# A change to a kernel

A Trainium2 kernel in Tile. Each change is traced through the code before it is run; then its result is given, and at the end why.

## The inputs

From the reference program:

~~~python
D_MODEL = 2048
BATCH = 1
SEQ = 256
DEPTH = 1
N_MIXERS = 4
MEM_LEN = 256
RMS_EPS = 1e-6
NEG = -1e30
BIG = 1e30
SSD_EXPAND = 2
SSD_D_INNER = SSD_EXPAND * D_MODEL
SSD_HEAD_DIM = 64
SSD_N_HEADS = SSD_D_INNER // SSD_HEAD_DIM
SSD_N_GROUPS = 8
SSD_HPG = SSD_N_HEADS // SSD_N_GROUPS
SSD_D_STATE = 128
SSD_CONV = 4
SSD_CHUNK = 128
SSD_CONV_DIM = SSD_D_INNER + 2 * SSD_N_GROUPS * SSD_D_STATE
SSD_IN_DIM = SSD_D_INNER + SSD_CONV_DIM + SSD_N_HEADS
NSA_HEAD_DIM = 128
NSA_N_HEADS = D_MODEL // NSA_HEAD_DIM
NSA_KV_GROUPS = 4
NSA_HPG = NSA_N_HEADS // NSA_KV_GROUPS
NSA_KV_DIM = NSA_KV_GROUPS * NSA_HEAD_DIM
NSA_CMP_BLOCK = 32
NSA_CMP_STRIDE = 16
NSA_CMP_HIDDEN = 256
NSA_SLC_BLOCK = 64
NSA_TOPK = 16
NSA_N_LOCAL = 2
NSA_WINDOW = 512
NSA_Q_BLOCK = 64
NSA_WIN_Q_BLOCK = 128
NSA_IN_DIM = NSA_N_HEADS * NSA_HEAD_DIM + 6 * NSA_KV_DIM + 3 * NSA_N_HEADS
SGU_CHUNK = 128
SGU_WIDTH = 2 * D_MODEL
SGU_GROUPS = 8
SGU_GROUP_DIM = SGU_WIDTH // SGU_GROUPS
XA_HEADS = 4
~~~

The reference program's inputs, by name, type and shape:

~~~text
x: float32 [1, 256, 2048]
mem: float32 [1, 256, 2048]
norm_pre: float32 [1, 3, 2048]
norm_post: float32 [1, 3, 2048]
norm_mem: float32 [1, 2048]
ssd_w_in: float32 [1, 2048, 10304]
ssd_conv_w: float32 [1, 4, 6144]
ssd_conv_b: float32 [1, 6144]
ssd_dt_bias: float32 [1, 64]
ssd_a_log: float32 [1, 64]
ssd_d: float32 [1, 64]
ssd_norm_g: float32 [1, 4096]
ssd_w_out: float32 [1, 4096, 2048]
nsa_w_in: float32 [0, 2048, 5168]
nsa_cmp_pos: float32 [0, 2, 32, 128]
nsa_cmp_w1: float32 [0, 2, 4096, 256]
nsa_cmp_w2: float32 [0, 2, 256, 128]
nsa_w_out: float32 [0, 2048, 2048]
sgu_w_in: float32 [0, 2048, 8192]
sgu_b_in: float32 [0, 8192]
sgu_ln_g: float32 [0, 4096]
sgu_w_spatial: float32 [0, 8, 128, 128]
sgu_b_spatial: float32 [0, 8, 128]
sgu_w_out: float32 [0, 4096, 2048]
pool_w_in: float32 [0, 2048, 2048]
pool_w_group: float32 [0, 4, 512, 512]
pool_scale: float32 [0, 4, 512]
pool_w_out: float32 [0, 2048, 2048]
xa_w_q: float32 [1, 2048, 512]
xa_w_kv: float32 [1, 2048, 1024]
xa_w_o: float32 [1, 512, 2048]
ffn_w_up: float32 [1, 2048, 11264]
ffn_conv_w: float32 [1, 3, 11264]
ffn_conv_b: float32 [1, 11264]
ffn_w_down: float32 [1, 5632, 2048]
~~~

## The kernel

This version passes the check below. Parts that the changes do not touch are left out, as marked.

~~~python
from contextlib import ExitStack
import concourse.bass as bass
import concourse.tile as tile
from concourse import mybir
from concourse._compat import with_exitstack
F32 = mybir.dt.float32
FR = mybir.dt.float32r
I32 = mybir.dt.int32
AF = mybir.ActivationFunctionType
OP = mybir.AluOpType
T = 256
DM = 2048
KD = DM // 128
DI = 4096
NH = 64
NG = 8
NP = DI // 128
XH = 4
# ... lines 19 to 30 left out
RAW_BUFS, SPLIT_BUFS = 3, 5
class Slot:
    def __init__(self):
        self.lanes, self.pe, self.early, self.late, self.tail, self.opener = [], {}, [], [], [], None
@with_exitstack
def hybrid_layer_kernel(ctx, tc, xT, memT, pvd, alog, w_dt, w_in, w_kv, w_q, w_out, w_o, w_up, w_dn, out):
    nc = tc.nc
    V, S, P, PE = nc.vector, nc.scalar, nc.gpsimd, nc.tensor
    consts = ctx.enter_context(tc.tile_pool(name="consts", bufs=1))
    rawp = ctx.enter_context(tc.tile_pool(name="raw", bufs=RAW_BUFS))
    splitp = ctx.enter_context(tc.tile_pool(name="split", bufs=SPLIT_BUFS))
    psum = ctx.enter_context(tc.tile_pool(name="psum", bufs=1, space=bass.MemoryType.PSUM))
    dram = ctx.enter_context(tc.tile_pool(name="dram", bufs=1, space=bass.MemoryType.DRAM))
    ctx.enter_context(tc.manual_schedule())
    pv = consts.tile([128, PVN], F32, name="pv")
# ... lines 46 to 53 stand in the diff
    after = consts.tile([128, 128], F32, name="after")
    fold = consts.tile([128, 64], F32, name="fold")
    ones = consts.tile([128, 1], F32, name="ones")
    mhalf = consts.tile([128, 2], F32, name="mhalf")
    ry = consts.tile([128, 2], F32, name="ry")
    def col(name, j):
        return pv[:, PV[name] + j:PV[name] + j + 1]
    chunks, hi_t, lo_t, raw_t = [], {}, {}, {}
    state = {"dma": 0, "hi": 0, "lo": 0, "limit": 0}
# ... lines 63 to 72 stand in the diff
            state["dma"] += 1
    def span(c, h):
# ... lines 75 to 82 stand in the diff
                lo = splitp.tile([128, 1024], FR, name="lo")
                hi_t[c, 0], lo_t[c, 0] = hi, lo
                r = raw_t[c][:, :1024].rearrange("p (k n) -> p k n", n=64)
                for t, q in ((hi, 0), (lo, 8)):
                    S.activation(t.rearrange("p (k a n) -> p k a n", a=2, n=64)[:, :, 0], r[:, q:q + 8], AF.Copy)
            return
        a, b = span(c, h)
        hi_t[c, h] = splitp.tile([128, 1024], FR, name="hi")
# ... lines 91 to 100 stand in the diff
                for t, q in ((hi_t[c, 0], 0), (lo_t[c, 0], 8)):
                    t4 = t.rearrange("p (k a n) -> p k a n", a=2, n=64)
                    V.tensor_tensor(t4[:, :, 1], r[:, q:q + 8], t4[:, :, 0].bitcast(F32), op=OP.subtract)
            return
        a, b = span(c, h)
        lo_t[c, h] = splitp.tile([128, 1024], FR, name="lo")
        V.tensor_tensor(lo_t[c, h][:, :b - a], raw_t[c][:, a:b], hi_t[c, h][:, :b - a].bitcast(F32),
# ... lines 108 to 114 left out
    def split_upto(e):
        while state["lo"] < min(e, 2 * len(chunks)):
            c, h = divmod(state["lo"], 2)
            hi_upto(state["lo"] + 1)
            split_lo(c, h)
            state["lo"] += 1
            if h == 1:
                dma_upto(c + 1 + RAW_BUFS)
    def fill():
# ... lines 124 to 129 stand in the diff
            for _ in g:
                fill()
    def w_part(c, k, which):
# ... lines 133 to 140 stand in the diff
        return len(slots) - 1
# ... lines 142 to 150 stand in the diff
        PE.matmul(ps, whi, xhi, start=start, stop=False)
        PE.matmul(ps, whi, xlo, start=False, stop=False)
        PE.matmul(ps, wlo, xhi, start=False, stop=stop)
    def hilo(dst, src, scale=None):
        hi, lo = dst
        if scale is None:
            S.activation(hi, src, AF.Copy)
            yield
            V.tensor_tensor(lo, src, hi.bitcast(F32), op=OP.subtract)
        else:
            S.activation(hi, src, AF.Copy, scale=scale)
            yield
            V.scalar_tensor_tensor(lo, src, scale, hi.bitcast(F32), op0=OP.mult, op1=OP.subtract)
    def now(g):
        for _ in g:
            pass
# ... lines 167 to 187 stand in the diff
                V.tensor_scalar(v, self.ps[:, 0:2], 1.0 / self.dim, EPS, op0=OP.mult, op1=OP.add)
            else:
                q = self.prior
                V.scalar_tensor_tensor(v, self.ps[:, 0:2], 1.0 / self.dim, q, op0=OP.mult, op1=OP.mult)
                V.tensor_tensor(v, v, q, op=OP.mult)
                V.tensor_scalar(v, v, EPS, None, op0=OP.add)
            P.tensor_tensor(r, v, mhalf, op=OP.pow)
# ... lines 195 to 207 stand in the diff
    V.memset(mhalf, -0.5)
    def make_consts():
        V.tensor_scalar(ident, jp, 0.0, None, op0=OP.is_equal)
        V.tensor_scalar(tri, jp, 0.0, None, op0=OP.is_ge)
        V.tensor_scalar(after, jp, 0.0, None, op0=OP.is_lt)
        V.tensor_tensor(fold, ident[:, 0:64], ident[:, 64:128], op=OP.add)
# ... lines 214 to 307 stand in the diff
        for t in range(2):
            PE.matmul(ps[:, t * NH:(t + 1) * NH], B["dtT"][:, t * 128:(t + 1) * 128], fold, start=True, stop=True)
        n = 2 * NH
# ... lines 311 to 328 stand in the diff
        for t in range(2):
            V.scalar_tensor_tensor(a[:, t * NH:(t + 1) * NH], dtt[:, t], -1.0, nega, op0=OP.mult, op1=OP.mult)
    def dt3():
        a = B["a"]
        ps = psum.tile([128, 512], F32, name="ms", bufs=2)
        for t in range(2):
            PE.matmul(ps[:, t * NH:(t + 1) * NH], tri, a[:, t * NH:(t + 1) * NH], start=True, stop=True)
        PE.matmul(ps[:, 2 * NH:3 * NH], after, a[:, :NH], start=True, stop=True)
        V.tensor_copy(acs.rearrange("p a b -> p (a b)"), ps[:, :2 * NH])
        S.activation(rem, ps[:, 2 * NH:3 * NH], AF.Copy)
    def dt4():
        ps = psum.tile([128, 512], F32, name="ms", bufs=2)
        for t in range(2):
            PE.transpose(ps[0:64, t * 128:(t + 1) * 128], acs[:, t], ident)
# ... lines 343 to 355 stand in the diff
        for j in (2, 1, 0):
            d = 3 - j
            V.scalar_tensor_tensor(u[:, d:], ps[:, :T - d], pv[:, w + j:w + j + 1], u[:, d:],
                                   op0=OP.mult, op1=OP.add)
        S.activation(dst, u, AF.Silu)
    def bc_post(which, blk):
        def post(ps):
            t = wA.tile([128, T], F32, name="xsT", bufs=2)
            yield from conv(ps, blk, t)
            yield
            d = wA.tile([128, 2 * T], FR, name=which, bufs=1)
            yield from hilo(halves(d), t)
            B[which] = d
        return post
    def cb_mm(g):
        def fn():
            ps = psum.tile([128, 512], F32, name="ms", bufs=2)
            b, c = B["BT"], B["CT"]
            for st, (o, l0) in enumerate(((0, 0), (256, 128))):
                bh, bl = b[:, st * 128:(st + 1) * 128], b[:, T + st * 128:T + (st + 1) * 128]
                mm3(ps[:, o:o + T - l0], bh, bl, c[:, l0:T], c[:, T + l0:], True, True)
            cb = wA.tile([128, 3, 128], F32, name="cbm", bufs=2)
            p3 = ps[:, :384].rearrange("p (a b) -> p a b", b=128)
            V.tensor_tensor(cb[:, 0:3:2], p3[:, 0:3:2], tri[:, None, :].to_broadcast([128, 2, 128]), op=OP.mult)
            S.activation(cb[:, 1], p3[:, 1], AF.Copy)
            B["cb", g] = cb
        return fn
    def load_rows(i):
        def fn():
            r = wA.tile([128, 2, T], F32, name="rows", bufs=3)
            src = rows_d[2 * i:2 * i + 2]
            nc.sync.dma_start(r, bass.AP(tensor=src.tensor, offset=src.offset, ap=[[0, 128], [T, 2], [1, T]]))
            B["rows", i] = r
        return fn
    def decay(i):
        def fn():
            r = B.pop(("rows", i))
            d = wA.tile([128, 768], F32, name="D", bufs=2)
# ... lines 394 to 402 left out
    def mk_m(i):
        def fn():
            d = B.pop(("D", i))
            d4 = d.rearrange("p (a h l) -> p a h l", a=3, h=2)
            cb = B["cb", i // 4]
            V.tensor_tensor(d4, d4, cb[:, :, None, :].to_broadcast([128, 3, 2, 128]), op=OP.mult)
            mh = wA.tile([128, 768], FR, name="Mh", bufs=1)
            ml = wA.tile([128, 768], FR, name="Ml", bufs=1)
            yield from hilo((mh, ml), d)
            B["M", i] = (mh, ml)
        return fn
    def xs_post(i):
        def post(ps):
            t = wA.tile([128, T], F32, name="xsT", bufs=2)
            yield from conv(ps, i, t)
            B["xsT", i] = t
        return post
    def xs_tr(i):
        def fn():
            t = B["xsT", i]
            ps = psum.tile([128, 512], F32, name="pt", bufs=1)
            for j in range(2):
                PE.transpose(ps[:, j * 128:(j + 1) * 128], t[:, j * 128:(j + 1) * 128], ident)
            B["pt", i] = ps
        return fn
    def xdt(i):
        def fn():
            ps = B.pop(("pt", i))
            f = wA.tile([128, T], F32, name="xd", bufs=1)
            V.tensor_tensor(f.rearrange("p (a h c) -> p a h c", a=2, h=2),
                            ps[:, :T].rearrange("p (a h c) -> p a h c", a=2, h=2),
                            dtt[:, :, 2 * i:2 * i + 2, None].to_broadcast([128, 2, 2, 64]), op=OP.mult)
            d = wA.tile([128, 2 * T], FR, name="xdr", bufs=1)
            yield from hilo(halves(d), f)
            B["xd", i] = d
        return fn
    def y_mm(i):
        def fn():
            mh, ml = B.pop(("M", i))
            d = B.pop(("xd", i))
            ps = psum.tile([128, 512], F32, name="py", bufs=1)
            mm3(ps[:, :], d[:, 0:128], d[:, 256:384], mh[:, 0:512], ml[:, 0:512], True, False)
            mm3(ps[:, 256:512], d[:, 128:256], d[:, 384:512], mh[:, 512:768], ml[:, 512:768], False, True)
            B["y", i] = ps
        return fn
    def z_post(i):
        def post(ps):
            t = wA.tile([128, T], F32, name="sz", bufs=2)
            S.activation(t, ps[:, :T], AF.Silu)
            B["sz", i] = t
        return post
    def y_post(i):
        def fn():
# ... lines 456 to 458 left out
            t = wA.tile([128, T], F32, name="yt", bufs=1)
# ... lines 460 to 466 left out
            sq = wA.tile([128, T], F32, name="sqy", bufs=2)
            P.tensor_tensor(sq, t, t, op=OP.mult)
            ssd_norm.add(sq, P)
        return fn
    def hook(s, kind, fn, k=None):
        x = sl(s)
        if kind == "pe":
            x.pe.setdefault(k, []).append(fn)
        else:
# ... lines 476 to 483 stand in the diff
            order += [("x", i), ("z", i)]
    order += [("wo2", j) for j in range(KD)]
    def wout_post(half, j):
        def post(ps):
            if half == 0:
                S.activation(m[:, j], ps[:, :T], AF.Copy)
                return
            V.tensor_tensor(m[:, j], ps[:, :T], m[:, j], op=OP.add)
# ... lines 492 to 524 stand in the diff
                hook(s + 3, "pe", y_mm(i), 6)
                hook(s + 3, "late", y_post(i))
            else:
                hook(s + 1, "pe", xs_tr(i), 14)
                hook(s + 1, "late", mk_m(i))
                hook(s + 1, "late", xdt(i))
# ... lines 531 to 574 stand in the diff
            t = B.pop(("vT", h))
            ps = psum.tile([128, 512], F32, name="pt", bufs=1)
            for j in range(2):
                PE.transpose(ps[:, j * 128:(j + 1) * 128], t[:, j * 128:(j + 1) * 128], ident)
            p3 = ps[:, :T].rearrange("p (a b) -> p a b", b=128)
            yield from hilo((B["V"][:, h, 0], B["V"][:, h, 1]), p3)
        return fn
    def q_post(h):
# ... lines 583 to 589 stand in the diff
        return post
    SC = 128 ** -0.5
    def s_mm(h):
        def fn():
            q = B.pop(("q", h))
# ... lines 595 to 601 stand in the diff
        def fn():
            wB = B["wB"]
# ... lines 604 to 614 stand in the diff
            B["p", h] = p
        return fn
    def p_tr(h):
        def fn():
            p = B.pop(("p", h))
            wB = B["wB"]
            ps = psum.tile([128, 512], F32, name="ms", bufs=2)
            for mt in range(2):
# ... lines 623 to 629 left out
    def o_mm(h):
        def fn():
            pt = B.pop(("pT", h))
            v = B["V"]
            ps = psum.tile([128, 512], F32, name="pt", bufs=1)
            for mt in range(2):
                mm3(ps[:, :T], v[:, h, 0, mt], v[:, h, 1, mt], pt[:, 0, mt * T:(mt + 1) * T],
                    pt[:, 1, mt * T:(mt + 1) * T], mt == 0, mt == 1)
            B["op", h] = ps
        return fn
    def o_post(h):
# ... lines 641 to 690 stand in the diff
            return B["o"][:, k]
        def __len__(self):
            return XH
# ... lines 694 to 715 stand in the diff
        yield
        for j in (1, 0):
            d = 2 - j
            V.scalar_tensor_tensor(u[:, d:], t[:, :T - d], pv[:, w + j:w + j + 1], u[:, d:],
                                   op0=OP.mult, op1=OP.add)
        if silu:
            s = wB.tile([128, T], F32, name="sg", bufs=2)
            S.activation(s, u, AF.Silu)
            return s
        return u
    def gate_post(f):
        def post(ps):
            B["gate", f] = yield from fconv(ps, f, "sg", True)
        return post
    def val_post(f):
        def post(ps):
            u = yield from fconv(ps, NF + f, "uv", False)
            V.tensor_tensor(u, u, B.pop(("gate", f)), op=OP.mult)
            yield from hilo(halves(G[:, f % GS]), u)
        return post
    def dn_post(si, j):
        def post(ps):
            wB = B["wB"]
            if si == 0:
                S.activation(m[:, j], ps[:, :T], AF.Copy)
                return
# ... lines 742 to 752 stand in the diff
    def add_up(f):
        nonlocal up_no
        if f == 0:
            s = add_block(w_up[up_no], 2048, movH, gate_post(f))
            add_block(w_up[up_no + 1], 2048, movH, val_post(f), lane_of=s)
        else:
            add_block(w_up[up_no], 2048, movH, gate_post(f))
            add_block(w_up[up_no + 1], 2048, movH, val_post(f))
# ... lines 761 to 763 left out
    for si, (f0, f1) in enumerate(SETS):
        while done < min(f1 + 1, NF):
            add_up(done)
            done += 1
        for j in range(KD):
            add_block(w_dn[si][j], (f1 - f0) * 128, [G[:, f % GS] for f in range(f0, f1)], dn_post(si, j))
# ... lines 770 to 790 stand in the diff
                run(ln[3], ps)
            prev = []
            for fn in hk.pe.pop(0, []):
                run(fn)
            hk.opener()
        split_upto(2 * need)
        for ln, ps in prev:
            if ln[3]:
                run(ln[3], ps)
        for fn in hk.early:
            run(fn)
        for ln in s.lanes:
            if ln[4]:
                ln[4]()
        lanes = [ln for ln in s.lanes if not ln[4]]
# ... lines 806 to 809 left out
        for k in range(nk):
            for ln, ps in zip(lanes, pss):
# ... lines 812 to 815 left out
                c, off, mov = ln[0], ln[1], ln[2]
# ... lines 817 to 821 left out
        for kk in sorted(hooks):
            for fn in hooks[kk]:
                run(fn)
        prev = list(zip(lanes, pss))
        for fn in hk.late + hk.tail:
            run(fn)
        hi_upto(state["limit"])
        split_upto(state["limit"] - 1)
    for ln, ps in prev:
# ... lines 831 to 843 stand in the diff
    def blocks(w, cols):
        k, n = w.shape
        return np.ascontiguousarray(w.reshape(k // 128, 128, n // cols, cols).transpose(2, 1, 0, 3))
# ... lines 847 to 855 stand in the diff
    dtb[:NH, 0] = a["ssd_dt_bias"][0]
    f["pvd"] = np.ascontiguousarray(np.concatenate([
        vec(a["norm_pre"][0]), vec(a["norm_post"][0]), vec(a["norm_mem"][0]),
        cw.reshape(4, 48, 128).transpose(2, 1, 0).reshape(128, -1), vec(a["ssd_conv_b"][0]),
        vec(a["ssd_norm_g"][0]), vec(np.repeat(a["ssd_d"][0], 64)),
        fw.reshape(3, 2 * NF, 128).transpose(2, 1, 0).reshape(128, -1), vec(a["ffn_conv_b"][0]), dtb], axis=1))
    f["alog"] = np.ascontiguousarray(a["ssd_a_log"][0].reshape(1, NH))
# ... lines 863 to 865 left out
    order = []
# ... lines 867 to 904 left out
~~~

## The check

Each version is built for the chip and then run in the instruction-level simulator with its race detector on. The run must end, and the outputs must be finite and agree with the reference within bounds. A version can fail by a data race, a semaphore race, a deadlock, NaN or inf, wrong values, a read of memory that it has not written, or a refusal by the build. The simulator fills memory that was never written with NaN and refuses most reads of bytes that still belong to an earlier tile. Tile gives a tile its slot at its first write; tiles of one tag take their slots in the order in which the code first writes them, while other ready work may be reordered; a deadlock over slots is found when the kernel is built. The race detector takes semaphore waits and drains, with what follows from them, as order. Queue order serves between TensorE's matmuls and transposes, except in the row-tile case below; on another engine it does not order a compute instruction's write after an earlier compute instruction's read, whatever the distance. It also counts as data races, when nothing orders them, two engines on one PSUM bank and 32-partition quadrant, reads included; two matmuls from different row tiles of one tiling mode into one bank and quadrant; and two Pool instructions in which different Q7 cores both read or both write the same 16 partitions, the cores being counted from each operand's start partition. A wait on an engine's compute instruction covers its earlier compute instructions. Most reads of SBUF or PSUM bytes last written under another tensor's name are refused, padding included.

## Change 1, to the kernel above

~~~diff
--- before.py
+++ after.py
@@ -46,8 +46,6 @@
     H = consts.tile([128, KD, 2 * T], FR, name="H")
     G = consts.tile([128, GS, 2 * T], FR, name="G")
     m = consts.tile([128, KD, T], F32, name="m")
-    KT = consts.tile([128, XH, 2 * T], FR, name="KT")
-    rmem = consts.tile([128, T], F32, name="rmem")
     jp = consts.tile([128, 128], I32, name="jp")
     ident = consts.tile([128, 128], F32, name="ident")
     tri = consts.tile([128, 128], F32, name="tri")
@@ -63,10 +61,7 @@
     def issue_dma(c):
         src, n = chunks[c][:2]
         raw_t[c] = rawp.tile([128, 2048], F32, name="raw")
-        pieces = chunks[c][3]
-        w = n // pieces
-        for j in range(pieces):
-            nc.sync.dma_start(raw_t[c][:, j * w:(j + 1) * w], src[:, j * w:(j + 1) * w])
+        nc.sync.dma_start(raw_t[c][:, :n], src)
     def dma_upto(c):
         while state["dma"] < min(c, len(chunks)):
             issue_dma(state["dma"])
@@ -75,8 +70,6 @@
         return h * 1024, min(chunks[c][1], (h + 1) * 1024)
     def split_hi(c, h):
         kind = chunks[c][2]
-        if kind == "mem":
-            return
         if kind == "dt":
             if h == 0:
                 hi = splitp.tile([128, 1024], FR, name="hi")
@@ -91,10 +84,6 @@
         S.activation(hi_t[c, h][:, :b - a], raw_t[c][:, a:b], AF.Copy)
     def split_lo(c, h):
         kind = chunks[c][2]
-        if kind == "mem":
-            if h == 0:
-                chunks[c][4](raw_t[c])
-            return
         if kind == "dt":
             if h == 0:
                 r = raw_t[c][:, :1024].rearrange("p (k n) -> p k n", n=64)
@@ -124,6 +113,14 @@
         if state["lo"] < state["hi"]:
             split_upto(state["lo"] + 1)
         hi_upto(min(state["hi"] + 1, state["limit"]))
+        step()
+    bg = []
+    def step(n=1):
+        while bg and n:
+            if next(bg[0], bg) is bg:
+                bg.pop(0)
+            else:
+                n -= 1
     def run(fn, *args):
         g = fn(*args)
         if hasattr(g, "__next__"):
@@ -133,8 +130,8 @@
         h, k = divmod(k, 8)
         return (hi_t if which == 0 else lo_t)[c, h][:, k * 128:(k + 1) * 128]
     slots = []
-    def new_chunk(src, n, kind="w", pieces=1, fn=None):
-        chunks.append((src, n, kind, pieces, fn))
+    def new_chunk(src, n, kind="w"):
+        chunks.append((src, n, kind))
         return len(chunks) - 1
     def slot():
         slots.append(Slot())
@@ -142,9 +139,9 @@
     hooked = {}
     def sl(i):
         return hooked.setdefault(i, Slot())
-    def add_block(src, n, mov, post, pieces=1, lane_of=None):
+    def add_block(src, n, mov, post, lane_of=None):
         s = slot() if lane_of is None else lane_of
-        c = new_chunk(src, n, pieces=pieces)
+        c = new_chunk(src, n)
         slots[s].lanes.append((c, 0, mov, post, None))
         return s
     def mm3(ps, whi, wlo, xhi, xlo, start, stop):
@@ -167,21 +164,31 @@
     def halves(t):
         return t[:, 0:T], t[:, T:2 * T]
     class Norm:
-        def __init__(self, pool, dim, rbc, prior=None, keep=None):
-            self.pool, self.dim, self.rbc, self.prior, self.keep, self.n = pool, dim, rbc, prior, keep, 0
-        def add(self, sq, eng=None):
+        def __init__(self, pool, dim, prior=None, keep=None, name="rb"):
+            self.pool, self.dim, self.prior, self.keep, self.name, self.n = pool, dim, prior, keep, name, 0
+        def add(self, sq, eng=None, last=False):
             if self.n == 0:
-                self.acc = sq
+                self.accs = [sq]
+            elif last:
+                self.accs.append(sq)
             else:
-                (eng or V).tensor_tensor(self.acc, self.acc, sq, op=OP.add)
+                (eng or V).tensor_tensor(self.accs[0], self.accs[0], sq, op=OP.add)
             self.n += 1
-        def pe1(self, accs=None):
+        def pe_add(self, sq, last):
+            if self.n == 0:
+                self.ps = psum.tile([128, 512], F32, name="ms", bufs=2)
+            for t in range(2):
+                PE.matmul(self.ps[:, t:t + 1], sq[:, t * 128:(t + 1) * 128], ones, start=(self.n == 0), stop=last,
+                          skip_group_check=True)
+            self.n += 1
+        def pe1(self):
             self.ps = psum.tile([128, 512], F32, name="ms", bufs=2)
-            accs = accs or [self.acc]
             for t in range(2):
-                for i, a in enumerate(accs):
+                for i, a in enumerate(self.accs):
                     PE.matmul(self.ps[:, t:t + 1], a[:, t * 128:(t + 1) * 128], ones, start=(i == 0),
-                              stop=(i == len(accs) - 1))
+                              stop=(i == len(self.accs) - 1))
+            self.root()
+        def root(self):
             v = self.pool.tile([128, 2], F32, name="nv", bufs=2)
             r = self.keep if self.keep is not None else self.pool.tile([128, 2], F32, name="nr", bufs=2)
             if self.prior is None:
@@ -195,13 +202,14 @@
             if self.prior is not None:
                 P.tensor_tensor(r, r, self.prior, op=OP.mult)
             self.r = r
-        def pe2(self):
-            if self.rbc is None:
-                return
+        def pe2(self, copy=True):
             ps = psum.tile([128, 512], F32, name="ms", bufs=2)
             for t in range(2):
                 PE.transpose(ps[:, t * 128:(t + 1) * 128], self.r[:, t:t + 1].to_broadcast([128, 128]), ident)
-            V.tensor_copy(self.rbc, ps[:, :T])
+            self.wide = ps[:, :T]
+            if copy:
+                self.rbc = self.pool.tile([128, T], F32, name=self.name, bufs=1 if self.name != "rb" else 2)
+                V.tensor_copy(self.rbc, ps[:, :T])
     nc.scalar.dma_start(pv, pvd)
     P.iota(jp, pattern=[[1, 128]], base=0, channel_multiplier=-1)
     V.memset(ones, 1.0)
@@ -214,94 +222,50 @@
     phA = ExitStack()
     wA = phA.enter_context(tc.tile_pool(name="wA", bufs=1))
     B = {}
-    mem_norm = Norm(wA, DM, rmem)
-    memsq = {}
-    def mem_to(dst, with_norm):
-        def make(half):
-            def fn(raw):
-                for k in range(8):
-                    kk = half * 8 + k
-                    src = raw[:, k * T:(k + 1) * T]
-                    now(hilo(halves(dst[:, kk]), src, col("gmem", kk)))
-                if with_norm:
-                    for j in range(4):
-                        sq = wA.tile([128, 768], F32, name="D", bufs=2)
-                        S.activation(sq[:, :512], raw[:, j * 512:(j + 1) * 512], AF.Square)
-                        if half == 0 and j == 0:
-                            memsq[0] = sq
-                        else:
-                            V.tensor_tensor(memsq[0][:, :512], memsq[0][:, :512], sq[:, :512], op=OP.add)
-                    if half == 1:
-                        V.tensor_tensor(memsq[0][:, :T], memsq[0][:, :T], memsq[0][:, T:512], op=OP.add)
-                        mem_norm.add(memsq[0][:, :T])
-            return fn
-        return make
-    mk = mem_to(G, True)
-    new_chunk(memT[0], 2048, "mem", 4, mk(0))
-    c_k0 = new_chunk(w_kv[0], 2048, pieces=4)
-    new_chunk(memT[1], 2048, "mem", 4, mk(1))
-    def k_post(h):
-        def post(ps):
-            t = wA.tile([128, T], F32, name="u", bufs=2)
-            V.tensor_tensor(t, ps[:, :T], rmem, op=OP.mult)
-            yield from hilo(halves(KT[:, h]), t)
-        return post
     movG = [G[:, k] for k in range(GS)]
     movH = [H[:, k] for k in range(KD)]
-    for h in range(XH):
-        if h == 0:
-            s = slot()
-            slots[s].lanes.append((c_k0, 0, movG, k_post(0), None))
-        else:
-            s = add_block(w_kv[h], 2048, movG, k_post(h))
-        if h == 0:
-            sl(s).pe.setdefault(16, []).extend([mem_norm.pe1, mem_norm.pe2])
-    rx = wA.tile([128, T], F32, name="rbA", bufs=1)
-    x_norm = Norm(wA, DM, rx)
-    def load_x(dst):
-        for j in range(4):
-            nc.sync.dma_start(dst[:, 4 * j:4 * j + 4], xT[:, 4 * j:4 * j + 4])
+    x_norm = Norm(wA, DM, name="rx")
+    def load_t(dst, src, j):
+        nc.sync.dma_start(dst[:, 4 * j:4 * j + 4], src[:, 4 * j:4 * j + 4])
     def x_sq():
-        acc = None
+        acc = wA.tile([128, 768], F32, name="D", bufs=2)[:, :512]
         for j in range(8):
-            sq = wA.tile([128, 768], F32, name="D", bufs=2)
-            S.activation(sq[:, :512].rearrange("p (a b) -> p a b", b=T), m[:, 2 * j:2 * j + 2], AF.Square)
-            if acc is None:
-                acc = sq
-            else:
-                V.tensor_tensor(acc[:, :512], acc[:, :512], sq[:, :512], op=OP.add)
-        V.tensor_tensor(acc[:, :T], acc[:, :T], acc[:, T:512], op=OP.add)
+            sq = acc if j == 0 else wA.tile([128, 2, T], F32, name="rows", bufs=3).rearrange("p a b -> p (a b)")
+            S.activation(sq.rearrange("p (a b) -> p a b", b=T), m[:, 2 * j:2 * j + 2], AF.Square)
+            if j:
+                V.tensor_tensor(acc, acc, sq, op=OP.add)
+        V.tensor_tensor(acc[:, :T], acc[:, :T], acc[:, T:], op=OP.add)
         x_norm.add(acc[:, :T])
-    def x_h(k0, k1):
-        def fn():
-            for k in range(k0, k1):
-                t = wA.tile([128, T], F32, name="u", bufs=2)
-                V.scalar_tensor_tensor(t, m[:, k], col("pre", k), rx, op0=OP.mult, op1=OP.mult)
-                now(hilo(halves(H[:, k]), t))
-        return fn
-    sl(1).early.append(x_sq)
-    sl(1).pe.setdefault(14, []).append(x_norm.pe1)
-    sl(2).pe.setdefault(2, []).append(x_norm.pe2)
-    sl(2).late.append(x_h(0, 6))
-    sl(3).early.append(x_h(6, 16))
+    def x_h():
+        for k in range(KD):
+            t = wA.tile([128, T], F32, name="u", bufs=3)
+            V.scalar_tensor_tensor(t, m[:, k], col("pre", k), x_norm.rbc, op0=OP.mult, op1=OP.mult)
+            yield from hilo(halves(H[:, k]), t)
+    def scaled(post):
+        def fn(ps):
+            t = wA.tile([128, T], F32, name="yt", bufs=1)
+            V.tensor_tensor(t, ps[:, :T], x_norm.rbc, op=OP.mult)
+            yield
+            g = post(t)
+            if g is not None:
+                yield from g
+        return fn
     dtt = wA.tile([128, 2, NH], F32, name="dtt", bufs=1)
     acs = wA.tile([128, 2, NH], F32, name="acs", bufs=1)
     rem = wA.tile([128, NH], F32, name="rem", bufs=1)
     nega = wA.tile([128, NH], F32, name="nega", bufs=1)
     rows_d = dram.tile([NH, T], F32, name="rows_d")
-    sd = slot()
-    c_dt = new_chunk(w_dt, 1024, "dt")
     def dt_lane():
         ps = psum.tile([128, 512], F32, name="pj", bufs=4)
         for k in range(KD):
             w = (hi_t if k < 8 else lo_t)[c_dt, 0][:, (k % 8) * 128:(k % 8 + 1) * 128]
-            PE.matmul(ps[:, :T], w, H[:, k, 0:T], start=(k == 0), stop=False)
-            PE.matmul(ps[:, :T], w, H[:, k, T:2 * T], start=False, stop=(k == KD - 1))
+            PE.matmul(ps[:, :T], w, G[:, k, 0:T], start=(k == 0), stop=False)
+            PE.matmul(ps[:, :T], w, G[:, k, T:2 * T], start=False, stop=(k == KD - 1))
         B["dtp"] = ps
-    slots[sd].lanes.append((c_dt, 0, None, None, dt_lane))
     def dt1():
-        t = wA.tile([128, T], F32, name="u", bufs=2)
-        S.activation(t, B["dtp"][:, :T], AF.Identity, bias=col("dtb", 0))
+        t = wA.tile([128, T], F32, name="u", bufs=3)
+        V.tensor_tensor(t, B["dtp"][:, :T], x_norm.rbc, op=OP.mult)
+        S.activation(t, t, AF.Identity, bias=col("dtb", 0))
         B["dtT"] = t
     def dt2():
         ps = psum.tile([128, 512], F32, name="ms", bufs=2)
@@ -311,18 +275,22 @@
         w = wA.tile([128, 768], F32, name="D", bufs=2)
         x, a, e, z, z2, p = (w[:, i * n:(i + 1) * n] for i in range(6))
         S.activation(x, ps[:, :n], AF.Copy)
+        S.activation(nega, nega, AF.Exp)
+        yield
         V.scalar_tensor_tensor(a, x, -1.0, x, op0=OP.mult, op1=OP.min)
-        S.activation(nega, nega, AF.Exp)
         S.activation(e, a, AF.Exp)
+        yield
         V.tensor_scalar(a, e, 2.0, None, op0=OP.add)
         V.reciprocal(p, a)
+        yield
         V.tensor_tensor(z, e, p, op=OP.mult)
         V.tensor_tensor(z2, z, z, op=OP.mult)
-        V.tensor_scalar(p, z2, 2.0 / 19, 2.0 / 17, op0=OP.mult, op1=OP.add)
-        for i in (15, 13, 11, 9, 7, 5, 3, 1):
-            V.tensor_tensor(p, p, z2, op=OP.mult)
-            V.tensor_scalar(p, p, 2.0 / i, None, op0=OP.add)
-        V.tensor_tensor(p, p, z, op=OP.mult)
+        yield
+        V.tensor_scalar(p, z2, 2.0 / 15, None, op0=OP.mult)
+        for i in (13, 11, 9, 7, 5, 3):
+            V.scalar_tensor_tensor(p, p, 2.0 / i, z2, op0=OP.add, op1=OP.mult)
+        V.scalar_tensor_tensor(p, p, 2.0, z, op0=OP.add, op1=OP.mult)
+        yield
         dt = dtt.rearrange("p a b -> p (a b)")
         V.scalar_tensor_tensor(dt, x, 0.0, p, op0=OP.max, op1=OP.add)
         B["a"] = a
@@ -343,13 +311,9 @@
         r = wA.tile([64, T], F32, name="rowt", bufs=1)
         S.activation(r, ps[0:64, :T], AF.Copy)
         nc.sync.dma_start(rows_d, r)
-    sl(sd + 1).early.append(dt1)
-    sl(sd + 1).pe.setdefault(5, []).append(dt2)
-    sl(sd + 2).pe.setdefault(3, []).append(dt3)
-    sl(sd + 2).pe.setdefault(7, []).append(dt4)
-    ssd_norm = Norm(wA, DI, None, keep=ry)
+    ssd_norm = Norm(wA, DI, keep=ry)
     def conv(ps, blk, dst):
-        u = wA.tile([128, T], F32, name="u", bufs=2)
+        u = wA.tile([128, T], F32, name="u", bufs=3)
         w = PV["cw"] + 4 * blk
         S.activation(u, ps[:, :T], AF.Identity, bias=col("cb", blk), scale=pv[:, w + 3:w + 4])
         yield
@@ -476,8 +440,9 @@
             getattr(x, kind).append(fn)
     order = []
     for g in range(NG):
-        order.append(("C", g))
-        order.append(("B", g))
+        order += [("C", g), ("B", g)]
+        if g == 0:
+            order.append(("dt", 0))
         if g == NG // 2:
             order += [("wo", j) for j in range(KD)]
         for i in range(4 * g, 4 * g + 4):
@@ -492,33 +457,61 @@
             for jj in (() if j < 2 else (0, 1, 2) if j == 2 else (j,)):
                 sq = B["wB"].tile([128, T], F32, name="sqB" if jj else "accB", bufs=2)
                 S.activation(sq, m[:, jj], AF.Square)
-                B["n1"].add(sq)
+                B["n1"].add(sq, last=jj == KD - 1)
         return post
     pos = {}
     for kind, i in order:
-        pos[kind, i] = slot()
+        pos[kind, i] = pos["C", 0] if (kind, i) == ("B", 0) else slot()
     def lane(s, src, n, mov, post):
         c = new_chunk(src, n)
         slots[s].lanes.append((c, 0, mov, post, None))
-    mk2 = mem_to(H, False)
+    first_h = pos["z", 1]
+    wrapped = {}
+    def mov_post(s, key, post):
+        if s >= first_h:
+            return movH, post
+        if s > pos["dt", 0]:
+            return movG, scaled(post)
+        wrapped[key] = scaled(post)
+        return movG, lambda ps: B.__setitem__(key, ps)
     blk_no = 0
     for kind, i in order:
         s = pos[kind, i]
         if kind in ("C", "B"):
             blk = 32 + (8 if kind == "C" else 0) + i
-            lane(s, w_in[blk_no], 2048, movH, bc_post(kind + "T", blk))
+            lane(s, w_in[blk_no], 2048, *mov_post(s, ("ps", kind), bc_post(kind + "T", blk)))
             blk_no += 1
             if kind == "B":
-                hook(s + 2, "pe", cb_mm(i), 2)
+                hook(s + 2, "pe", cb_mm(i), 8 if i == 0 else 2)
+        elif kind == "dt":
+            c_dt = new_chunk(w_dt, 1024, "dt")
+            slots[s].lanes.append((c_dt, 0, None, None, dt_lane))
+            hook(s, "pe", x_norm.pe1, 0)
+            hook(s, "pe", x_norm.pe2, 0)
+            hook(s, "late", lambda: bg.append(x_h()))
+            for q in ("C", "B"):
+                hook(s, "late", lambda q=q: wrapped["ps", q](B.pop(("ps", q))))
+            hook(s + 1, "early", dt1)
+            hook(s + 1, "pe", dt2, 10)
+            hook(s + 2, "pe", dt3, 6)
+            hook(s + 2, "pe", dt4, 13)
         elif kind == "x":
-            lane(s, w_in[blk_no], 2048, movH, xs_post(i))
+            lane(s, w_in[blk_no], 2048, *mov_post(s, None, xs_post(i)))
             blk_no += 1
+            d = 2 if i < 2 else 0
             if i % 2 == 0:
-                hook(s - 1 if i else s, "early", load_rows(i))
-                hook(s - 1 if i else s, "early", load_rows(i + 1))
-                hook(s + 1, "early", decay(i))
-                hook(s + 1, "early", decay(i + 1))
-            if i < NP - 1:
+                r = s + 2 if i == 0 else s - 1
+                hook(r, "early", load_rows(i))
+                hook(r, "early", load_rows(i + 1))
+                hook(s + 1 + d, "early", decay(i))
+                hook(s + 1 + d, "early", decay(i + 1))
+            if i < 2:
+                hook(s + 2, "pe", xs_tr(i), 4 if i == 0 else 12)
+                hook(s + 2, "late", xdt(i))
+                hook(s + 3 if i == 0 else s + 2, "late", mk_m(i))
+                hook(s + 4 if i == 0 else s + 3, "pe", y_mm(i), 6 if i == 0 else 10)
+                hook(s + 4 if i == 0 else s + 3, "late", y_post(i))
+            elif i < NP - 1:
                 hook(s + 2, "early", mk_m(i))
                 hook(s + 2, "pe", xs_tr(i), 4)
                 hook(s + 2, "late", xdt(i))
@@ -531,44 +524,60 @@
                 hook(s + 2, "pe", y_mm(i), 6)
                 hook(s + 2, "pe", y_post(i), 7)
         elif kind == "z":
-            lane(s, w_in[blk_no], 2048, movH, z_post(i))
+            lane(s, w_in[blk_no], 2048, *mov_post(s, None, z_post(i)))
             blk_no += 1
         else:
             half = 0 if kind == "wo" else 1
             lane(s, w_out[half * KD + i], 2048, movG, wout_post(half, i))
-            if half == 1 and i in (4, 6):
-                new_chunk(memT[i // 2 - 2], 2048, "mem", 1, mk2(i // 2 - 2))
-    last_w_in = pos["z", NP - 1]
-    w2_0, w2_end = pos["wo2", 0], pos["wo2", KD - 1]
+    hook(first_h, "early", lambda: step(10 ** 6))
+    w2_0 = pos["wo2", 0]
     def open_b():
         phA.close()
         wB = B["wB"] = ctx.enter_context(tc.tile_pool(name="wB", bufs=1))
         B["x"] = wB.tile([128, KD, T], F32, name="x", bufs=1)
-        B["r1"] = wB.tile([128, T], F32, name="rbB", bufs=2)
-        B["n1"] = Norm(wB, DM, B["r1"], prior=ry)
+        B["n1"] = Norm(wB, DM, prior=ry)
+        B["nm"] = Norm(wB, DM, name="rmem")
+        B["K"] = B["o"] = wB.tile([128, XH, 2 * T], FR, name="KT", bufs=1)
         B["V"] = wB.tile([128, XH, 2, 2, 128], FR, name="Vt", bufs=1)
-        B["o"] = KT
-        load_x(B["x"])
+        for j in range(4):
+            load_t(B["x"], memT, j)
+        bg.append(mem_job())
+    def mem_job():
+        wB = B["wB"]
+        for k in range(KD):
+            x = B["x"][:, k]
+            yield from hilo(halves(H[:, k]), x, col("gmem", k))
+            sq = wB.tile([128, T], F32, name="sqB" if k else "accB", bufs=2)
+            S.activation(sq, x, AF.Square)
+            B["nm"].add(sq, P)
+            if k % 4 == 3:
+                load_t(B["x"], xT, k // 4)
     open_slot = w2_0 + 2
     hook(open_slot, "pe", ssd_norm.pe1, 0)
     sl(open_slot).opener = open_b
-    def res_block(k, gpost, rbc, gpre, dst, norm):
+    hook(w2_0 + KD - 1, "late", lambda: step(10 ** 6))
+    def res_block(k, gpost, rbc, gpre, dst):
         wB = B["wB"]
         x = B["x"][:, k]
         t = wB.tile([128, T], F32, name="rt", bufs=2)
         V.scalar_tensor_tensor(t, m[:, k], col("post", gpost * KD + k), rbc, op0=OP.mult, op1=OP.mult)
-        V.tensor_tensor(x, x, t, op=OP.add)
-        now(hilo(halves(dst[:, k]), x, col("pre", gpre * KD + k)))
+        (P if k % 2 else V).tensor_tensor(x, x, t, op=OP.add)
+        yield from hilo(halves(dst[:, k]), x, col("pre", gpre * KD + k))
         sq = wB.tile([128, T], F32, name="accB" if k == 0 else "sqB", bufs=2)
         S.activation(sq, x, AF.Square)
-        norm.add(sq, P)
-    s0 = len(slots)
+        return sq
     def v_post(h):
         def post(ps):
             wB = B["wB"]
             t = wB.tile([128, T], F32, name="ev", bufs=2)
-            V.tensor_tensor(t, ps[:, :T], rmem, op=OP.mult)
+            V.tensor_tensor(t, ps[:, :T], B["nm"].rbc, op=OP.mult)
             B["vT", h] = t
+        return post
+    def k_post(h):
+        def post(ps):
+            t = B["wB"].tile([128, T], F32, name="ev", bufs=2)
+            V.tensor_tensor(t, ps[:, :T], B["nm"].rbc, op=OP.mult)
+            yield from hilo(halves(B["K"][:, h]), t)
         return post
     def v_tr(h):
         def fn():
@@ -583,7 +592,7 @@
         def post(ps):
             wB = B["wB"]
             t = wB.tile([128, T], F32, name="ev", bufs=2)
-            V.tensor_tensor(t, ps[:, :T], B["r2"], op=OP.mult)
+            V.tensor_tensor(t, ps[:, :T], B["n2"].rbc, op=OP.mult)
             q = wB.tile([128, 2 * T], FR, name="q", bufs=2)
             yield from hilo(halves(q), t)
             B["q", h] = q
@@ -595,7 +604,7 @@
             ps = psum.tile([128, 512], F32, name="py", bufs=1)
             for t in range(2):
                 mm3(ps[:, t * T:(t + 1) * T], q[:, t * 128:(t + 1) * 128], q[:, T + t * 128:T + (t + 1) * 128],
-                    KT[:, h, 0:T], KT[:, h, T:], True, True)
+                    B["K"][:, h, 0:T], B["K"][:, h, T:], True, True)
             B["s", h] = ps
         return fn
     def smax(h):
@@ -604,11 +613,13 @@
             s3 = B.pop(("s", h)).rearrange("p (t k) -> p t k", t=2)
             mx = wB.tile([128, 2], F32, name="mx", bufs=2)
             sm = wB.tile([128, 2], F32, name="sm", bufs=2)
+            yield
             V.tensor_reduce(mx, s3, axis=mybir.AxisListType.X, op=OP.max)
             V.tensor_scalar(mx, mx, -SC, None, op0=OP.mult)
             p = wB.tile([128, 2, T], F32, name="p", bufs=1)
             for t in range(2):
                 S.activation(p[:, t], s3[:, t], AF.Exp, bias=mx[:, t:t + 1], scale=SC, accum_out=sm[:, t:t + 1])
+            yield
             V.reciprocal(sm, sm)
             for t in range(2):
                 V.tensor_scalar(p[:, t], p[:, t], sm[:, t:t + 1], None, op0=OP.mult)
@@ -641,50 +652,54 @@
         def fn():
             yield from hilo(halves(B["o"][:, h]), B.pop(("op", h))[:, :T])
         return fn
-    n_v = 3
-    vs = {}
-    for h in range(n_v):
-        vs[h] = add_block(w_kv[XH + h], 2048, movH, v_post(h))
-    qs = {}
+    at = {}
+    for kind, h in (("k", 0), ("k", 1), ("k", 2), ("k", 3), ("v", 0), ("v", 1), ("q", 0), ("q", 1), ("q", 2), ("v", 2),
+                    ("q", 3), ("v", 3)):
+        if kind == "k":
+            at[kind, h] = add_block(w_kv[h], 2048, movH, k_post(h))
+        elif kind == "v":
+            at[kind, h] = add_block(w_kv[XH + h], 2048, movH, v_post(h))
+        else:
+            at[kind, h] = add_block(w_q[h], 2048, movG, q_post(h))
+    s_k0, s_q0, s_wo = at["k", 0], at["q", 0], at["v", 3] + 1
+    hook(s_k0, "pe", lambda: B["nm"].pe1(), 2)
+    hook(s_k0, "pe", lambda: B["n1"].pe1(), 6)
+    hook(s_k0, "pe", lambda: B["nm"].pe2(), 7)
+    hook(s_k0, "pe", lambda: B["n1"].pe2(), 12)
+    def res1():
+        B["n2"] = Norm(B["wB"], DM)
+        for k in range(KD):
+            sq = yield from res_block(k, 0, B["n1"].rbc, 1, G)
+            B["n2"].add(sq, P)
+    hook(s_k0, "late", lambda: bg.append(res1()))
+    for s in range(s_k0, s_q0 - 1):
+        hook(s, "late", lambda: step(4))
+    hook(s_q0, "early", lambda: step(10 ** 6))
+    hook(s_q0, "pe", lambda: B["n2"].pe1(), 12)
+    hook(s_q0, "pe", lambda: B["n2"].pe2(), 16)
     for h in range(XH):
-        qs[h] = add_block(w_q[h], 2048, movG, q_post(h))
-    for h in range(n_v, XH):
-        vs[h] = add_block(w_kv[XH + h], 2048, movH, v_post(h))
+        s = at["q", h]
+        hook(s + 1, "pe", s_mm(h), 6)
+        hook(s + 1, "late", smax(h))
+        if h < XH - 1:
+            hook(s + 2, "pe", p_tr(h), 8)
+            hook(s + 3, "pe", o_mm(h), 4)
+            hook(s + 3, "pe", o_post(h), 5)
+        else:
+            hook(s + 1, "tail", p_tr(h))
     for h in range(XH):
-        hook(vs[h] + 1, "pe", v_tr(h), 4 if h < n_v else 0)
-    hook(vs[0], "pe", lambda: B["n1"].pe1(), 8)
-    hook(vs[0], "pe", lambda: B["n1"].pe2(), 14)
-    def n2_start():
-        B["r2"] = B["wB"].tile([128, T], F32, name="rbB", bufs=2)
-        B["n2"] = Norm(B["wB"], DM, B["r2"])
-    hook(vs[0], "late", n2_start)
-    def res1(k0, k1):
-        def fn():
-            for k in range(k0, k1):
-                res_block(k, 0, B["r1"], 1, G, B["n2"])
-        return fn
-    hook(vs[0], "late", res1(0, 4))
-    hook(vs[1], "early", res1(4, 8))
-    hook(vs[1], "late", res1(8, 11))
-    hook(vs[2], "early", res1(11, 16))
-    hook(qs[0], "pe", lambda: B["n2"].pe1(), 12)
-    hook(qs[0], "pe", lambda: B["n2"].pe2(), 16)
-    for h in range(XH):
-        s = qs[h]
-        hook(s + 1, "pe", s_mm(h), 8)
-        hook(s + 1, "late", smax(h))
-    movO = None
-    so = {}
+        hook(at["v", h] + 1, "pe", v_tr(h), 2)
+    hook(s_wo, "pe", o_mm(XH - 1), 6)
+    hook(s_wo, "pe", o_post(XH - 1), 7)
     def wo_post(j):
         def post(ps):
             wB = B["wB"]
             sq = wB.tile([128, T], F32, name="accB" if j == 0 else "sqB", bufs=2)
             if j == 0:
-                B["r3"] = wB.tile([128, T], F32, name="rbB", bufs=2)
-                B["n3"] = Norm(wB, DM, B["r3"])
+                B["n3"] = Norm(wB, DM)
+            S.activation(sq, ps[:, :T], AF.Square)
             S.activation(m[:, j], ps[:, :T], AF.Copy)
-            S.activation(sq, ps[:, :T], AF.Square)
-            B["n3"].add(sq)
+            B["n3"].add(sq, last=j == KD - 1)
         return post
     class MovO:
         def __getitem__(self, k):
@@ -694,22 +709,12 @@
     for j in range(KD):
         if j % 4 == 0:
             c = new_chunk(w_o[j // 4], 2048)
-        so[j] = slot()
-        slots[so[j]].lanes.append((c, 4 * (j % 4), MovO(), wo_post(j), None))
-    for h in range(XH):
-        s = qs[h]
-        if h < XH - 1:
-            hook(s + 2, "pe", p_tr(h), 4)
-            hook(s + 2, "pe", o_mm(h), 12)
-            hook(s + 2, "late", o_post(h))
-        else:
-            hook(vs[n_v], "tail", p_tr(h))
-            hook(so[0], "pe", o_mm(h), 0)
-            hook(so[0], "pe", o_post(h), 0)
+        s = s_wo if 0 < j < 4 else slot()
+        slots[s].lanes.append((c, 4 * (j % 4), MovO(), wo_post(j), None))
     def fconv(ps, blk, dst_name, silu):
         wB = B["wB"]
         t = wB.tile([128, T], F32, name="ev", bufs=2)
-        V.tensor_tensor(t, ps[:, :T], B["r4"], op=OP.mult)
+        V.tensor_tensor(t, ps[:, :T], B["n4"].rbc, op=OP.mult)
         u = wB.tile([128, T], F32, name="fu", bufs=2)
         w = PV["fw"] + 3 * blk
         S.activation(u, t, AF.Identity, bias=col("fb", blk), scale=pv[:, w + 2:w + 3])
@@ -742,11 +747,11 @@
             V.tensor_tensor(m[:, j], ps[:, :T], m[:, j], op=OP.add)
             if si == len(SETS) - 1:
                 if j == 0:
-                    B["r5"] = wB.tile([128, T], F32, name="rbB", bufs=2)
-                    B["n5"] = Norm(wB, DM, B["r5"])
+                    B["n5"] = Norm(wB, DM)
                 sq = wB.tile([128, T], F32, name="accB" if j == 0 else "sqB", bufs=2)
                 S.activation(sq, m[:, j], AF.Square)
-                B["n5"].add(sq)
+                S.activation(m[:, j], m[:, j], AF.Copy, scale=col("post", 2 * KD + j))
+                B["n5"].add(sq, last=j == KD - 1)
         return post
     up_no = 0
     first_up = len(slots)
@@ -770,21 +775,43 @@
     def chain3():
         B["n3"].pe1()
         B["n3"].pe2()
-        B["r4"] = B["wB"].tile([128, T], F32, name="rbB", bufs=2)
-        B["n4"] = Norm(B["wB"], DM, B["r4"])
-        for k in range(KD):
-            res_block(k, 1, B["r3"], 2, H, B["n4"])
+        B["n4"] = Norm(B["wB"], DM)
+    def res2(k):
+        def fn():
+            B["sq", k] = yield from res_block(k, 1, B["n3"].rbc, 2, H)
+        return fn
     hook(first_up, "pe", chain3, 0)
-    hook(first_up, "pe", lambda: B["n4"].pe1(), 32)
-    hook(first_up, "pe", lambda: B["n4"].pe2(), 32)
+    for k in range(KD):
+        hook(first_up, "pe", res2(k), 2 * k)
+        hook(first_up, "pe", lambda k=k: B["n4"].pe_add(B.pop(("sq", k)), k == KD - 1), 2 * k + 2)
+    hook(first_up, "pe", lambda: B["n4"].root(), 2 * KD)
+    hook(first_up, "pe", lambda: B["n4"].pe2(), 2 * KD)
+    for c in (0, 1):
+        raw_t[c] = rawp.tile([128, 2048], F32, name="raw")
+        for h in range(2):
+            hi_t[c, h] = splitp.tile([128, 1024], FR, name="hi")
+            lo_t[c, h] = splitp.tile([128, 1024], FR, name="lo")
+    for j in range(4):
+        load_t(m, xT, j)
+        for c in (0, 1):
+            nc.sync.dma_start(raw_t[c][:, 512 * j:512 * (j + 1)], chunks[c][0][:, 512 * j:512 * (j + 1)])
+        if j == 0:
+            nc.scalar.dma_start(nega, bass.AP(tensor=alog.tensor, offset=alog.offset, ap=[[0, 128], [1, NH]]))
+    state.update(dma=2, hi=4, lo=4)
     dma_upto(3)
-    load_x(m)
-    nc.scalar.dma_start(nega, bass.AP(tensor=alog.tensor, offset=alog.offset, ap=[[0, 128], [1, NH]]))
     make_consts()
+    for j in range(4):
+        for k in range(4 * j, 4 * j + 4):
+            now(hilo(halves(G[:, k]), m[:, k], col("pre", k)))
+        for c in (0, 1):
+            q = slice(512 * (j % 2), 512 * (j % 2) + 512)
+            hi, lo = hi_t[c, j // 2][:, q], lo_t[c, j // 2][:, q]
+            now(hilo((hi, lo), raw_t[c][:, 512 * j:512 * (j + 1)]))
+    x_sq()
     prev = []
     for i, s in enumerate(slots):
         hk = sl(i)
-        need = max(3, max(ln[0] for ln in s.lanes) + 1)
+        need = max(ln[0] for ln in s.lanes) + 1
         state["limit"] = 2 * need + SPLIT_BUFS - 2
         if hk.opener:
             for ln, ps in prev:
@@ -831,13 +858,12 @@
         run(ln[3], ps)
     n5, wB = B["n5"], B["wB"]
     n5.pe1()
-    n5.pe2()
-    for k in range(KD):
-        t = wB.tile([128, T], F32, name="rt", bufs=2)
-        V.scalar_tensor_tensor(t, m[:, k], col("post", 2 * KD + k), B["r5"], op0=OP.mult, op1=OP.mult)
-        (P if k % 4 == 3 else V).tensor_tensor(m[:, k], B["x"][:, k], t, op=OP.add)
-        if k % 2:
-            nc.sync.dma_start(out[:, k - 1:k + 1], m[:, k - 1:k + 1])
+    n5.pe2(copy=False)
+    for j in range(KD // 2):
+        k = slice(2 * j, 2 * j + 2)
+        V.tensor_tensor(m[:, k], m[:, k], n5.wide[:, None, :].to_broadcast([128, 2, T]), op=OP.mult)
+        (P if j in (0, 2, 4) else V).tensor_tensor(m[:, k], B["x"][:, k], m[:, k], op=OP.add)
+        nc.sync.dma_start(out[:, k], m[:, k])
 def _layout(inp):
     import numpy as np
     a = {k: np.asarray(v) for k, v in inp.items()}
@@ -847,9 +873,8 @@
     def vec(v):
         return np.asarray(v).reshape(-1, 128).T
     f = {}
-    f["xT"] = np.ascontiguousarray(a["x"][0].T.reshape(KD, 128, T).transpose(1, 0, 2))
-    mt = a["mem"][0].T.reshape(2, 8, 128, T).transpose(0, 2, 1, 3)
-    f["memT"] = np.ascontiguousarray(mt).reshape(2, 128, 8 * T)
+    for n, v in (("xT", a["x"]), ("memT", a["mem"])):
+        f[n] = np.ascontiguousarray(v[0].T.reshape(KD, 128, T).transpose(1, 0, 2))
     cw = a["ssd_conv_w"][0]
     fw = a["ffn_conv_w"][0]
     dtb = np.zeros((128, 1), np.float32)
~~~

### Trace

1. The hunks in order.
- Consts: `KT`, `rmem` removed.
- `issue_dma`: one DMA per chunk; "mem" chunks gone.
- `fill` calls `step()`, which advances generators in `bg`.
- `new_chunk`/`add_block` lose arguments.
- `Norm`: `accs` list, `pe_add`, `root`, and `pe2` allocating `rb`/`rx`/`rmem`.
- Phase A: x·pre goes straight to `G`; `x_h` fills `H` in the background; `scaled` uses tag `yt`; `u` has 3 bufs.
- dt lane: reads `G`; `dt2` has yields and a shorter series.
- Order: C0 and B0 share slot 0; hooks for i = 0, 1 shift; `mov_post` picks `G` or `H`.
- `open_b`/`mem_job`: memory goes through `B["x"]` into `H`; `KT` now in `wB`.
- Attention: k, v, q slots reordered; `res1` in the background; smax yields.
- `s_wo` holds four lanes.
- FFN: `chain3` split into `res2(k)` and `n4.pe_add`.
- Driver: first two chunks by hand, `need` without 3.
- Tail: PSUM broadcast. `_layout`: memT shaped as xT.

2. Startup. Are the chunk counters consistent? Chunks 0 (C0), 1 (B0), 2 (dt) take the three `raw` slots; `state.update(dma=2, hi=4, lo=4)` then `dma_upto(3)` issues chunk 2. Four `hi` and four `lo` tiles of five are used. In slot 0, need = 2 and limit = 7, so hi index 6 is chunk 3, half 0. Its DMA is issued at the latest by `dma_upto(c + 1 + RAW_BUFS)` when `split_upto` passes index 5: c = 2 gives 6. The body of `hi_upto` and part of the lane loop are left out, so this is not settled further.

3. The sixth `hi` tile, chunk 3 half 0, needs (0,0) released. Its readers are PE at k = 0..7 of slot 0, whose operands come only from instructions emitted before the loop. No cycle is visible.

4. `G` as input. Slots: C0/B0 0, dt 1, x0 2, z0 3, x1 4, z1 5, so `first_h` = 5. Slots 0 to 4 read `G`; the first `y_post(0)` runs late in slot 6. Is `H` full by slot 5? `hook(first_h, "early", lambda: step(10 ** 6))` drains `x_h` before slot 5's matmuls are emitted. `x_h` was queued late in slot 1, after `x_norm.pe2` wrote `rbc`.

5. `u`, 3 bufs: live at once are dtT (slot 2 early to `dt2`), one conv `u` and one `x_h` tile; `x_h` takes its next only after emitting its `lo`. Three suffice. For `pj`, C, B, dt and x0 make four; the wrapped posts of C and B are emitted late in slot 1, before slot 3 needs a fifth.

6. Middle trips for i = 0, 1. rows: load 0, 1 in slot 4, after `dt4` writes `rows_d` in slot 3; decay 0, 1 in slot 5 early, registered ahead of load 2, 3. D: decay 0, 1 in slot 5, consumed by `mk_m` in slots 5 and 6 late, next decay in slot 7. Mh: `mk_m(0)` slot 5, `y_mm(0)` slot 6 at 6, `mk_m(1)` slot 6 late. xdr: slot 4, read in slot 6 at 6, rewritten slot 6 late. pt: slots 4, 6, 8. Each reader precedes the next writer.

7. `mem_job` overwrites `H` from slot w2_0+2 at the earliest; the last `H` lane is z31 at w2_0−1. It reloads a four-block piece of `B["x"]` with xT only after `k % 4 == 3`, so reads of that piece are already emitted and Tile orders the DMA after them. The job ends with `step(10 ** 6)` late in w2_0+15, before the first k slot.

8. accB, sqB: `nm` and `n1` each hold an accB; both are read by pe1 at counts 2 and 6 of `s_k0`, ahead of `res1`. The last sqB of `n1` is held only to count 6, and `mem_job` has finished. Two buffers suffice.

9. `B["o"]` aliases `B["K"]`. With k0 at slot 0 of this phase: `s_mm(0)` slot 7, `o_post(0)` slot 9; `s_mm(3)` slot 11, `o_post(3)` slot 12. Each head's read is emitted before its overwrite.

10. In `s_wo`, nk is 4, yet `o_mm(3)` is hooked at 6 and `o_post(3)` at 7. Do they come after the k = 3 read? The printed lane loop is nested, and the two-lane first up slot uses keys up to `2 * KD`, with `res2(k)` at `2 * k`; the keys therefore appear to count lane steps. With four lanes, k = 3 begins at 12, after 7. The counting line is left out; that reading is the consistent one. `v_tr(3)` at 2 precedes `o_mm(3)`.

11. `n4.pe_add`. Its lines: `for t in range(2): PE.matmul(self.ps[:, t:t + 1], ..., start=(self.n == 0), stop=last, skip_group_check=True)`. Both columns lie in one `ms` bank, and the output has 128 partitions, so all four quadrants. Trip n = 0: t = 0 writes column 0 with start; t = 1 writes column 1, also with start.

12. Is column 0's written bit still set afterwards? The Trainium skill's PSUM page states that a first-of-group matmul clears the bits over the whole 2 KiB bank in the quadrants it writes, leaving the data, and that two groups open together in one bank and quadrant cannot both use it. So t = 1 clears column 0's bit.

13. Trip n = 1, t = 0: start is false and the bit is clear, so the matmul overwrites column 0; block 0's sum of squares is lost. Column 1's bit is set, so it adds. Middle trip n = 8: both add. Last, n = 15: column 0 holds blocks 1..15, column 1 holds 0..15. `skip_group_check=True` switches off a check; it sets no bits.

14. In contrast, `pe1` loops t outside and i inside: column 0's group is complete before column 1's start, and only its data is then read. That form is sound.

15. Effect: `root` divides by 2048, so tokens 0..127 get a mean square without 128 of the 2048 channels, about 15/16 of the true value, and r about 3 percent too large. `fconv` multiplies by `B["n4"].rbc`. The later `n5` normalisation removes a pure scale, but conv bias, SiLU and the mixing across token 128 do not scale purely. The values stay finite.

16. Tail: the V multiply takes `m` from SBUF and one PSUM operand, which is legal; P's add uses SBUF only. `S.activation(m[:, j], m[:, j], AF.Copy, scale=...)` follows the square and feeds the tail, matching the removed scale. Space: 9 KiB leave consts and 9 KiB enter `wB`; `wA` trades `rbA` for `rx` and gains one `u`.

17. Weighing: the bit clear in step 13 happens on every schedule, since TensorE order is fixed. The unseen lines of steps 2 and 10 leave only weaker doubts. The forecast is a complete, finite run whose first 128 tokens carry a wrong FFN normaliser, outside the bounds unless those are loose.

Verdict before the run: it gives wrong values (chance of passing: 15 in 100).

### Result

The version deadlocked.

~~~text
DeadlockException: Deadlock detected!
Tile raw_10371 (needed by I-10372, InstDMACopy from kernel.py::64) is waiting for a slot of tag 'raw' (without tag= or offset=, a tile's tag is its name) of pool 'raw' (bufs=3); all of that tag's slots are held by raw_10170, raw_10248, raw_10307.
Tile hi_10352 (needed by I-10353, InstActivation from kernel.py::84) is waiting for a slot of tag 'hi' (without tag= or offset=, a tile's tag is its name) of pool 'split' (bufs=5); all of that tag's slots are held by hi_10164, hi_10240, hi_10242, hi_10303, hi_10332.
If the tiles on a line above must be live at the same time, raise bufs= for their tag or give some of them another tag.
  line 925, in kernel: with _tile.TileContext(nc) as tc:
~~~

## Trying a fix

The message has `hi_10352` waiting for one of five `hi` slots and `raw_10371` waiting for chunk c+2's `raw`, which that split reads. Counting tile numbers back gives the first up slot, lanes c and c+1: `hi_10164` to `hi_10303` are their four halves, `hi_10332` index 2c+4, `hi_10352` index 2c+5. The limit, 2(c+2)+3 = 2c+7, allows two halves beyond five. Index 2c+5's copy is emitted at the yield of `res2(1)`; its slot frees only after k = 7 matmuls, whose `H` blocks come from `res2` copies behind it on ScalarE. Splitting `chain3` into `hook(first_up, "pe", res2(k), 2 * k)` set this off. This repair counts look-ahead from the oldest chunk read; changing the limit covers every fill. Trace steps 11 to 13 also found the second `start` in `pe_add`, mended here.

~~~diff
--- before.py
+++ after.py
@@ -179,5 +179,5 @@
                 self.ps = psum.tile([128, 512], F32, name="ms", bufs=2)
             for t in range(2):
-                PE.matmul(self.ps[:, t:t + 1], sq[:, t * 128:(t + 1) * 128], ones, start=(self.n == 0), stop=last,
+                PE.matmul(self.ps[:, t:t + 1], sq[:, t * 128:(t + 1) * 128], ones, start=(self.n == 0 and t == 0), stop=last,
                           skip_group_check=True)
             self.n += 1
@@ -813,5 +813,5 @@
         hk = sl(i)
         need = max(ln[0] for ln in s.lanes) + 1
-        state["limit"] = 2 * need + SPLIT_BUFS - 2
+        state["limit"] = 2 * min(ln[0] for ln in s.lanes) + SPLIT_BUFS
         if hk.opener:
             for ln, ps in prev:
~~~

Single-chunk slots keep their limit; two-chunk slots now stop at index 2c+4, so no split emitted inside a slot waits for that slot's own matmuls. In `pe_add` one start clears the bank, column 1 then overwrites on clear bits, and all later blocks add. Slot 0 also looks ahead less: chunk 3 is loaded at the start of slot 1, still before its use. The remaining risk is left-out lane code and faults that the build error hid, such as a race or a loose bound. Chance of passing: 81 in 100.

The patched version passed the check.

The build's deadlock is gone and the check passes; the patched version was not run on a chip. The limit line cures the cycle and gives up two halves of look-ahead in the two-chunk slots. By the same count, lowering the limit inside `chain3` should also serve, but that was not run. The body of `hi_upto` and part of the lane loop are left out; that index 2c+5's copy falls at the yield of `res2(1)` is inferred from the tile numbers. The `pe_add` hunk was not tested alone. Of "whose `H` blocks come from `res2` copies behind it", blocks 0 and 1 are copied ahead of the waiting activation; only 2 to 7 are behind.

## Why change 1 failed

The rule is Tile's: a tile gets its slot at its first write, and tiles of one tag are first written in code order. That order alone does not bind other work, but the kernel enters `tc.manual_schedule()`, and the deadlock implies that ScalarE then keeps the code's order, so a waiting activation holds up what follows it there. Before the change `chain3` emitted all of `H` ahead of the slot's matmuls.

For the second fault the rule is the Trainium skill's PSUM page: one start per bank and quadrant while groups are open there. Before the change `pe1` finished each column's group before the next start.

On a chip. The build stops while the instructions are being ordered, so no program exists and nothing reaches a chip.

The trace in hindsight. Step 3 went wrong by stopping at slot 0: "Its readers are PE at k = 0..7 of slot 0, whose operands come only from instructions emitted before the loop." That holds for slot 0, where `G` is filled beforehand, but `first_up` is the other slot with two chunks and makes its operand `H` inside the loop. Steps 10 and 11 visited that slot without counting `hi` tiles, and step 17 forecast a complete run.

Steps 11 to 13 and 15 read a second fault out of `pe_add` by the PSUM rule, and the patched version mends it. The deadlock hid it in the failing version, and the patched version that passed has both hunks, so no printed run shows whether the values would have left the bounds. Step 17's own condition, "unless those are loose", stays open in the printed runs.

To carry over. When prefetch into a fixed pool is bounded by a slot's last chunk, count the tiles from its first unread chunk in every multi-lane slot. If the count exceeds the buffers, check whether the engine that fills the extra tile must later produce operands for the matmuls that free one.
